# A change to a kernel

A Trainium2 kernel in Tile. Each change is traced through the code before it is run; then its result is given, and at the end why.

## The inputs

From the reference program:

~~~python
D_MODEL = 2048
BATCH = 1
SEQ = 256
DEPTH = 1
N_MEM = 256
MIX_W = D_MODEL // 2
GLA_HEADS = 4
GLA_DV = MIX_W // GLA_HEADS
GLA_DK = GLA_DV // 2
GLA_RANK = 16
GLA_TAU = 16.0
GLA_CHUNK = 64
SB_HEADS = 8
SB_DH = MIX_W // SB_HEADS
SB_BLOCK = 128
MEM_HEADS = 4
MEM_DH = MIX_W // MEM_HEADS
N_BRANCH = 3
D_FF = int(math.ceil(8 * D_MODEL / 3 / 256) * 256)
EPS = 1e-6
SPLIT_SIZES = [
    GLA_HEADS * GLA_DK,
    GLA_HEADS * GLA_DK,
    GLA_HEADS * GLA_DV,
    GLA_HEADS * GLA_DV,
    GLA_RANK,
    SB_HEADS * SB_DH,
    SB_HEADS * SB_DH,
    SB_HEADS * SB_DH,
    MEM_HEADS * MEM_DH,
    N_BRANCH * D_MODEL,
]
IN_W = int(sum(SPLIT_SIZES))
SPLIT_POINTS = [int(p) for p in np.cumsum(SPLIT_SIZES)[:-1]]
kernel_name = "hybrid_gla_stickbreaking_memxattn_gated"
_drawn_inputs = setup_inputs
def setup_inputs(seed: int = 0) -> dict:
    key = jax.random.key(seed)
    ks = jax.random.split(key, 24)
    L, D = DEPTH, D_MODEL
    def w(k, shape, fan_in):
        return jax.random.normal(k, shape, jnp.float32) * (fan_in ** -0.5)
    def gain(k, shape):
        return 1.0 + 0.02 * jax.random.normal(k, shape, jnp.float32)
    return {
        "x": jax.random.normal(ks[0], (BATCH, SEQ, D), jnp.float32),
        "mem": jax.random.normal(ks[1], (BATCH, N_MEM, D), jnp.float32),
        "attn_norm": gain(ks[2], (L, D)),
        "w_in": w(ks[3], (L, D, IN_W), D),
        "gla_w_a2": w(ks[4], (L, GLA_RANK, GLA_HEADS * GLA_DK), GLA_RANK),
        "gla_b_a": 0.1 * jax.random.normal(ks[5], (L, GLA_HEADS * GLA_DK), jnp.float32),
        "gla_out_norm": gain(ks[6], (L, GLA_DV)),
        "w_br_gla": w(ks[7], (L, GLA_HEADS * GLA_DV, D), GLA_HEADS * GLA_DV),
        "sb_q_norm": gain(ks[8], (L, SB_DH)),
        "sb_k_norm": gain(ks[9], (L, SB_DH)),
        "w_br_sb": w(ks[10], (L, SB_HEADS * SB_DH, D), SB_HEADS * SB_DH),
        "mem_norm": gain(ks[11], (L, D)),
        "w_mem_kv": w(ks[12], (L, D, 2 * MEM_HEADS * MEM_DH), D),
        "mem_q_norm": gain(ks[13], (L, MEM_DH)),
        "mem_k_norm": gain(ks[14], (L, MEM_DH)),
        "w_br_mem": w(ks[15], (L, MEM_HEADS * MEM_DH, D), MEM_HEADS * MEM_DH),
        "w_o": w(ks[16], (L, D, D), D),
        "ffn_norm": gain(ks[17], (L, D)),
        "w_gate_up": w(ks[18], (L, D, 2 * D_FF), D),
        "w_down": w(ks[19], (L, D_FF, D), D_FF),
    }
def setup_inputs(seed=0):
    import zlib
    import numpy as np
    out = dict(_drawn_inputs(seed))
    spreads = {}
    factors = {'attn_norm': 3.408,
     'gla_b_a': 4.056,
     'gla_out_norm': 8.0,
     'sb_q_norm': 29.378,
     'sb_k_norm': 25.3,
     'mem_norm': 8.0,
     'mem_q_norm': 8.0,
     'mem_k_norm': 8.0,
     'ffn_norm': 12.112}
    for name, (base, spread) in spreads.items():
        noise = np.random.default_rng([zlib.crc32(name.encode()), seed]).standard_normal(out[name].shape)
        drawn = base * np.exp(spread * noise) if base else spread * noise
        out[name] = __import__('jax').numpy.asarray(drawn.astype(out[name].dtype))
    for name, factor in factors.items():
        out[name] = (out[name] * factor).astype(out[name].dtype)
    return out
~~~

## The kernel

This version passes the check below.

~~~python
from contextlib import ExitStack
import numpy as np
import concourse.bass as bass
import concourse.tile as tile
from concourse import mybir
from concourse._compat import with_exitstack
F32 = mybir.dt.float32
F32R = mybir.dt.float32r
I32 = mybir.dt.int32
AF = mybir.ActivationFunctionType
ALU = mybir.AluOpType
AX = mybir.AxisListType
P = 128
T = 256
D = 2048
KD = D // P
NB = 512
KG = 4
MIX = 1024
GH, GDK, GDV, GR, GC = 4, 128, 256, 16, 64
SH, SD = 8, 128
MH, MD = 4, 256
FF = 5632
EPS = 1e-6
TAU = 16.0
SP = KG
PAD = 96
A_GA = 3072
O_GQ, O_GK, O_GV, O_GR, O_SQ = 0, 512, 1024, 2048, 3072
O_SK, O_SV, O_MQ, O_G = O_SQ + MIX, O_SQ + 2 * MIX, O_SQ + 3 * MIX, O_SQ + 4 * MIX
VECS = {
    "mem_norm": 16,
    "attn_norm": 16,
    "ffn_norm": 16,
    "mem_k_norm": 2,
    "mem_q_norm": 2,
    "gla_out_norm": 2,
    "sb_q_norm": 1,
    "sb_k_norm": 1,
}
C_ID, C_STRICT, C_CAUSAL = 0, P, 2 * P
C_R = 3 * P
R_LATER, R_ONES, R_TRI, R_REST, R_IND = (P * i for i in range(5))
R_W = R_IND + 2
C_W = C_R + R_W
def constants():
    i, j = np.arange(P)[:, None], np.arange(P)[None, :]
    same = (i // GC) == (j // GC)
    blocks = [
        i == j,
        i < j,
        (i <= j) & same,
        i > j,
        np.ones((P, P), bool),
        (i <= j) & same,
        (i > j) & same,
        (i // GC) == np.arange(P // GC)[None, :],
    ]
    scale = [1, 1, 1, 1, 1, 1 / TAU, 1 / TAU, 1 / TAU]
    return np.concatenate([b.astype(np.float32) * np.float32(s) for b, s in zip(blocks, scale)], 1)
@with_exitstack
def trunk(ctx: ExitStack, tc: tile.TileContext, a, out):
    nc = tc.nc
    PS = bass.MemoryType.PSUM
    dve, act, pe = nc.vector, nc.scalar, nc.tensor
    const = ctx.enter_context(tc.tile_pool(name="const", bufs=1))
    IT = 2 * NB
    dram = ctx.enter_context(tc.tile_pool(name="dram", bufs=1, space=bass.MemoryType.DRAM))
    free_raw, splits, turn = [], [], [0]
    def widen(name, raw, w):
        pool = ctx.enter_context(tc.tile_pool(name=name, bufs=1, side="right", reuse_waits="tile"))
        free_raw.extend([(pool, raw)] * raw)
        splits.extend([(pool, w)] * w)
    pad = ctx.enter_context(tc.tile_pool(name="pad", bufs=1, side="right"))
    pad.tile([P, PAD], F32, name="pad")
    widen("ring1", 3, 4)
    small = ctx.enter_context(tc.tile_pool(name="small", bufs=2))
    main = ctx.enter_context(tc.tile_pool(name="main", bufs=1))
    xpool = ctx.enter_context(tc.tile_pool(name="xpool", bufs=1))
    ps = ctx.enter_context(tc.tile_pool(name="ps", bufs=4, space=PS))
    def acc():
        return ps.tile([P, NB], F32, tag="acc", name="acc", bufs=4)
    def tmp():
        return ps.tile([P, NB], F32, tag="tmp", name="tmp", bufs=4)
    background = []
    def step():
        while background:
            try:
                return next(background[0])
            except StopIteration:
                background.pop(0)
    def flush():
        while background:
            step()
    def pipelined(stages, n, gap):
        for r in range(n + gap * (len(stages) - 1)):
            for i in reversed(range(len(stages))):
                j = r - gap * i
                if 0 <= j < n:
                    stages[i](j)
                    yield
    def split(hi, lo, src, scale=None):
        if scale is None:
            act.copy(hi, src)
            dve.tensor_tensor(lo, src, hi.bitcast(F32), op=ALU.subtract)
        else:
            act.activation(hi, src, AF.Copy, scale=scale)
            dve.scalar_tensor_tensor(lo, src, scale, hi.bitcast(F32), op0=ALU.mult, op1=ALU.subtract)
    def rsqrt_mean(ss, n, width):
        m = small.tile([P, width], F32, name="rs_m", bufs=4)
        dve.tensor_scalar(m[:], ss, 1.0 / n, EPS, op0=ALU.mult, op1=ALU.add)
        h = small.tile([P, width], I32, name="rs_h", bufs=4)
        dve.tensor_scalar(h[:], m[:].bitcast(I32), 1, None, op0=ALU.logical_shift_right)
        yi = small.tile([P, width], I32, name="rs_i", bufs=4)
        dve.tensor_scalar(yi[:], h[:], float(0x5F3759DF), -1.0, op0=ALU.subtract, op1=ALU.mult)
        y = yi[:].bitcast(F32)
        for k in range(4):
            t = small.tile([P, width], F32, name="rs_t", bufs=4)
            dve.scalar_tensor_tensor(t[:], y, -0.5, y, op0=ALU.mult, op1=ALU.mult)
            dve.tensor_tensor(t[:], t[:], m[:], op=ALU.mult)
            yn = small.tile([P, width], F32, name=f"rs_y{k}", bufs=4)
            dve.scalar_tensor_tensor(yn[:], t[:], 1.5, y, op0=ALU.add, op1=ALU.mult)
            y = yn[:]
        return y
    def loads():
        slot = free_raw.pop(0)
        buf = slot[0].tile([P, KG, NB], F32, tag="raw", name="raw", bufs=slot[1])
        return buf, lambda: free_raw.append(slot)
    def parts():
        turn[0] += 1
        pool, n = splits[turn[0] % len(splits)]
        return [pool.tile([P, IT], F32R, tag=f"w{x}", name=f"w{x}", bufs=n) for x in "hl"]
    def piece():
        return kit.tile([P, NB], F32, tag="cv", name="cv", bufs=8)
    def gemm(xs, w, c0, row0=0, first=(), load=nc.sync.dma_start):
        o = [acc() for _ in range(2)]
        nk = len(xs)
        sizes = list(first)
        sizes += [min(KG, nk - k) for k in range(sum(sizes), nk, KG)]
        k0 = 0
        for n in sizes:
            xp = [x() if callable(x) else x for x in xs[k0 : k0 + n]]
            raw, done = loads()
            r0 = row0 + k0
            load(raw[:, :n], w[c0 // NB, :, r0 : r0 + n])
            for g in range(0, n, 2):
                m = min(2, n - g)
                wh, wl = (x[:].rearrange("p (k n) -> p k n", k=2) for x in parts())
                split(wh[:, :m], wl[:, :m], raw[:, g : g + m])
                if g + m == n:
                    done()
                for t in range(2):
                    s = slice(t * P, (t + 1) * P)
                    for j in range(m):
                        xh, xl = xp[g + j]
                        k = k0 + g + j
                        pe.matmul(o[t][:], xh[:, s], wh[:, j], start=k == 0, stop=False)
                        pe.matmul(o[t][:], xh[:, s], wl[:, j], start=False, stop=False)
                        pe.matmul(o[t][:], xl[:, s], wh[:, j], start=False, stop=k == nk - 1)
                step()
            k0 += n
        return o
    def sgemm(xs, forms, w, blks, p, row0=0, late=False):
        nk = len(xs)
        o = {(t, j): acc() for t in range(2) for j in range(2)}
        x0, x1 = tmp(), tmp()
        c, q, loaded, begun = {}, {}, {}, set()
        def load(j, k):
            raw, done = loads()
            n = min(KG, nk - k)
            nc.sync.dma_start(raw[:, :n], w[blks[j], :, row0 + k : row0 + k + n])
            return raw, done
        def mm(dst, xp, wh, wl, last):
            xh, xl = xp
            pe.matmul(dst[:], xh, wh, start=id(dst) not in begun, stop=False, skip_group_check=True)
            begun.add(id(dst))
            pe.matmul(dst[:], xh, wl, start=False, stop=False, skip_group_check=True)
            pe.matmul(dst[:], xl, wh, start=False, stop=last, skip_group_check=True)
        def half(raw, g):
            wh, wl = (x[:].rearrange("p (k n) -> p k n", k=2) for x in parts())
            split(wh, wl, raw[:, g : g + 2])
            return wh, wl
        def prod(dst, left, b, last, *sums):
            for g in range(0, p, 2):
                for to, of in sums:
                    x, y = (q[i][0][:, g : g + 2] for i in (to, of))
                    dve.tensor_tensor(x, x, y, op=ALU.add)
                wh, wl = half(q[b][0], g)
                for i in range(2):
                    mm(dst, left[g + i], wh[:, i], wl[:, i], last and g + i == p - 1)
                step()
        def single(h, t):
            return [[x[:, t * P : (t + 1) * P] for x in xs[h * SP + i]] for i in range(SP)]
        def formed(f):
            return [[x[:, f, i] for x in forms] for i in range(SP)]
        def put(at, *src):
            if late or at[0]:
                c[at] = piece()
                dst = c[at][:]
            else:
                dst = o[at][:]
                begun.add(id(o[at]))
            if len(src) == 1:
                act.copy(dst, src[0][:])
            else:
                dve.tensor_tensor(dst, src[0][:], src[1][:], op=ALU.subtract)
        def fetch(i, j, k):
            q[i] = load(j, k)
            loaded.update({(j, k + g): (q[i][0], g, None) for g in range(p, SP, 2)})
        def p1():
            fetch(21, 0, SP)
            prod(x0, single(1, 0), 21, False)
            put((0, 0), x0)
        def p2(last):
            fetch(11, 0, 0)
            prod(o[0, 0], single(0, 0), 11, last)
        def p3(last):
            if 12 not in q:
                fetch(12, 1, 0)
            prod(o[0, 1], formed(0), 12, last)
        def q4(last):
            prod(o[1, 0], single(0, 1), 11, last, (11, 21))
        def p5():
            fetch(22, 1, SP)
            prod(x1, formed(1), 21, True, (21, 22))
            c["p5"] = piece()
            act.copy(c["p5"][:], x1[:])
        def p6():
            if 12 not in q:
                fetch(12, 1, 0)
            nc.gpsimd.dma_start(q[22][0][:, :p], q[12][0][:, :p], accum_op=ALU.add)
            prod(x0, formed(2), 21, False, (21, 12))
            put((0, 1), c["p5"], x0)
        def p7():
            prod(x0, formed(3), 22, True)
            put((1, 0), x0)
            put((1, 1), c["p5"], x0)
        def rest(j, k, last):
            if (j, k) not in loaded:
                raw, done = load(j, k)
                loaded.update({(j, k + g): (raw, g, done if g or k + 2 == nk else None) for g in (0, 2)})
            raw, g, done = loaded[j, k]
            wh, wl = half(raw, g)
            if done:
                done()
            for t in range(2):
                for i in range(2):
                    xp = [x[:, t * P : (t + 1) * P] for x in xs[k + i]]
                    mm(o[t, j], xp, wh[:, i], wl[:, i], (t, j) in last and i == 1)
            step()
        r0, r1 = ([(rest, j, k) for k in range(2 * SP, nk, 2)] for j in range(2))
        l21, l22, l11, l12 = (
            [(rest, j, k + g) for g in range(p, SP, 2)] for j, k in ((0, SP), (1, SP), (0, 0), (1, 0))
        )
        a, b, e, f, g, h, i = ((x,) for x in (p1, p2, p3, q4, p5, p6, p7))
        if late:
            seq = [a, *l21, b, *l11, *r0, *r1[:1], (flush,), g, *l22, *r1[1:2], h, e, *l12, *r1[2:3], i, f, *r1[3:]]
        elif p == SP:
            seq = [a, g, *r0[:2], h, *r0[2:], e, *r1[:2], i, b, *r1[2:3], f, *r1[3:]]
        else:
            seq = [a, *l21, g, *r0[:2], h, *r0[2:], e, *l12, *r1[:1], i, *l22, b, *l11, *r1[1:3], f, *r1[3:]]
        uses = {21: [a, g, h, f, *l21], 22: [g, h, i, *l22], 11: [b, f, *l11], 12: [h, e, *l12]}
        into = {p2: [(0, 0)], p3: [(0, 1)], q4: [(1, 0)]}
        todo = [into.get(x[0], [(t, x[1]) for t in range(2)] if len(x) > 1 else []) for x in seq]
        gone = []
        for n, (what, *args) in enumerate(seq):
            left = {at for later in todo[n + 1 :] for at in later}
            last = [at for at in todo[n] if at not in left]
            what(*args, *([last] if args else [bool(last)] if what in into else []))
            for x, by in uses.items():
                if (what, *args) in by and not any(y in by for y in seq[n + 1 :]):
                    q[x][1]()
            for j in range(2):
                if j not in gone and (p7,) not in seq[n + 1 :] and not {(0, j), (1, j)} & left:
                    gone.append(j)
                    def result(t, j=j):
                        if (t, j) in c:
                            dve.tensor_tensor(c[t, j][:], o[t, j][:], c[t, j][:], op=ALU.add)
                            return c[t, j][:]
                        return o[t, j][:]
                    yield j, result
    def make_forms(parts, place):
        def add(dst, a, b, op=ALU.add):
            dve.tensor_tensor(dst, a, b, op=op)
        def make():
            a = {}
            for k in range(2):
                for i in range(2):
                    at = piece()
                    a[i, k] = at[:].rearrange("p (k t) -> p k t", k=SP)
                    n = 0
                    for h, l in parts:
                        m = h.shape[1]
                        lo, hi = max(k * SP, n), min((k + 1) * SP, n + m)
                        if lo < hi:
                            add(
                                a[i, k][:, lo - k * SP : hi - k * SP],
                                *(x[:, lo - n : hi - n, i * P : (i + 1) * P].bitcast(F32) for x in (h, l)),
                            )
                        n += m
                yield
            a11, a12, a21, a22 = a[0, 0], a[0, 1], a[1, 0], a[1, 1]
            add(a21, a22, a21, ALU.subtract)
            add(a22, a12, a22, ALU.subtract)
            add(a12, a21, a12, ALU.subtract)
            add(a11, a11, a12)
            yield
            for f, s in enumerate((a11, a21, a12, a22)):
                split(place[0][:, f], place[1][:, f], s)
                if f % 2:
                    yield
        background.append(make())
        return place
    def transpose(dst, src):
        pe.transpose(dst, src, ident)
    def load_T(tiles, src, gain, stage):
        have, at = set(), []
        for h, l in tiles:
            at += [(h[:, k], l[:, k]) for k in range(h.shape[1])]
        def chunk(k):
            if k not in have:
                g, G = (k, 1) if k < 2 else (k // 2 * 2, 2)
                have.update(range(g, g + G))
                r = stage.tile([P, 2, T], F32, name="xraw", tag="xraw", bufs=6)
                (nc.scalar if g == 0 and src is a["memT"] else nc.sync).dma_start(
                    r[:, :G], src[g * P : (g + G) * P, :].rearrange("(g p) t -> p g t", p=P)
                )
                if g == 0 and src is a["memT"]:
                    first()
                for j in range(G):
                    split(*at[g + j], r[:, j], gain[:, g + j : g + j + 1])
            return at[k]
        return [lambda k=k: chunk(k) for k in range(KD)]
    def token_rstd(name, src, r, n):
        ss = const.tile([P, 2], F32, name=f"{name}_ss")
        for t in range(2):
            raw, done = loads()
            x = raw[:].rearrange("p g n -> p (g n)")
            nc.sync.dma_start(x, src[t * P : (t + 1) * P, :])
            act.activation(x, x, AF.Square, accum_out=ss[:, t : t + 1])
            done()
            yield
        y = rsqrt_mean(ss[:], D, 2)
        dve.tensor_copy(r[:], y)
        dve.tensor_scalar(n[:], y, -1.0, None, op0=ALU.mult)
    def evac(dst, o, rstd):
        for t in range(2):
            act.activation(dst[:, t], o[t][:], AF.Copy, scale=rstd[:, t : t + 1])
    def project(dst, xs, w, c0, rstd):
        for n in range(0, MIX, NB):
            evac(dst[:, :, n : n + NB], gemm(xs, w, c0 + n), rstd)
    def normed_T(dst, src, heads, dim, gain, scratch):
        ss = small.tile([P, 2, heads], F32, name="hn_ss")
        for t in range(2):
            for n in range(0, MIX, NB):
                sq = scratch()
                act.activation(sq[:], src[:, t, n : n + NB], AF.Square)
                dve.tensor_reduce(
                    ss[:, t, n // dim : (n + NB) // dim],
                    sq[:].rearrange("p (h d) -> p h d", d=dim),
                    axis=AX.X,
                    op=ALU.add,
                )
            yield
        y = rsqrt_mean(ss[:].rearrange("p t h -> p (t h)"), dim, 2 * heads)
        for t in range(2):
            v = src[:, t].rearrange("p (h d) -> p h d", h=heads)
            dve.tensor_tensor(
                v, v, y[:, t * heads : (t + 1) * heads].unsqueeze(2).to_broadcast([P, heads, dim]), op=ALU.mult
            )
            yield
        yield
        e = dim // P
        for c in range(0, 8, 2 * e):
            for q in range(e):
                p = tmp()
                for i in range(2):
                    ch = c + q + i * e
                    for t in range(2):
                        transpose(p[:, i * T + t * P : i * T + (t + 1) * P], src[:, t, ch * P : (ch + 1) * P])
                d = dst[:, c + q : c + q + e + 1 : e, :]
                dve.tensor_scalar(
                    d, p[:].rearrange("p (c t) -> p c t", c=2), gain[:, q : q + 1], None, op0=ALU.mult
                )
                yield
    w_in, w_kv = a["w_in"], a["w_mem_kv"]
    vecs = const.tile([P, sum(VECS.values())], F32, name="vecs")
    def first():
        nc.scalar.dma_start(vecs[:], a["vecs"])
        act.preload_act_table_set("natural_log_exp_and_others")
    gain, i = {}, 0
    for n, cols in VECS.items():
        gain[n] = vecs[:, i : i + cols]
        i += cols
    g_mem, g_attn, g_ffn = gain["mem_norm"], gain["attn_norm"], gain["ffn_norm"]
    g_mk, g_mq, g_sk = gain["mem_k_norm"], gain["mem_q_norm"], gain["sb_k_norm"]
    g_gla = gain["gla_out_norm"]
    opool = tc.alloc_tile_pool(name="opool", bufs=2)
    sec = tc.alloc_tile_pool(name="sec", bufs=1)
    def section(name, tag):
        return sec.tile([P, 2, MIX], F32, tag=tag, name=name)
    def pair(name):
        t = main.tile([P, 2, 2, MIX], F32, tag="resid", name=name)
        return t[:, 0], t[:, 1]
    def chunks(t):
        return t.rearrange("p a b -> p (a b)").rearrange("p (c t) -> p c t", c=8)
    mk, mkT = section("mk", "a"), chunks(section("mkT", "b")[:])
    mv, mqT = pair("mv_mqT")
    mqT = chunks(mqT)
    mempool = tc.alloc_tile_pool(name="mempool", bufs=2)
    zeros = mempool.tile([P, NB], mybir.dt.bfloat16, name="zeros", bufs=1)
    dve.memset(zeros[:], 0.0)
    idle = tmp()
    for _ in range(8):
        pe.matmul(idle[:], zeros[:, :P], zeros[:], start=True, stop=True)
    def outT():
        return [opool.tile([P, 8, T], F32R, tag=f"o{x}", name=f"o{x}") for x in "hl"]
    mems = load_T([outT(), outT()], a["memT"], g_mem, mempool)
    cst = const.tile([P, C_R], F32, name="cst")
    cr = const.tile([P, R_W], F32R, name="cr")
    r_mem, nr_mem, r_x, nr_x = (const.tile([P, 2], F32, name=n) for n in ("r_mem", "nr_mem", "r_x", "nr_x"))
    def load_consts():
        raw, done = loads()
        r = raw[:].rearrange("p g n -> p (g n)")
        nc.sync.dma_start(r[:, :C_W], a["consts"])
        act.copy(cst[:], r[:, :C_R])
        act.copy(cr[:], r[:, C_R:C_W])
        done()
        yield
    o = gemm(mems, w_kv, 0, first=(1, 1, 2))
    ident = cst[:, C_ID : C_ID + P]
    strict = cst[:, C_STRICT : C_STRICT + P]
    causal = cst[:, C_CAUSAL : C_CAUSAL + P]
    xtiles = [xpool.tile([P, KD, T], F32R, name=f"xT{x}", tag=f"xT{x}") for x in "hl"]
    xs = load_T([xtiles], a["xT"], g_attn, mempool)
    ind = cr[:, R_IND : R_IND + 2]
    later, ones, tri, rest = (cr[:, i : i + P] for i in (R_LATER, R_ONES, R_TRI, R_REST))
    g_sqs = const.tile([P, 1], F32, name="g_sqs")
    dve.tensor_scalar(g_sqs[:], gain["sb_q_norm"], SD**-0.5, None, op0=ALU.mult)
    background += [token_rstd("mem", a["mem"], r_mem, nr_mem), load_consts()]
    o1 = gemm(mems, w_kv, NB)
    flush()
    evac(mk[:, :, :NB], o, r_mem)
    evac(mk[:, :, NB:], o1, r_mem)
    def load_x():
        for k in range(0, KD, 2):
            xs[k]()
            yield
    background.append(normed_T(mkT, mk, MH, MD, g_mk, lambda: mempool.tile([P, NB], F32, name="hn_sq", tag="hn")))
    background.append(load_x())
    background.append(token_rstd("x", a["x"], r_x, nr_x))
    project(mv, mems, w_kv, MIX, r_mem)
    flush()
    xs = [x() for x in xs]
    mempool.release()
    att = tc.alloc_tile_pool(name="att", bufs=2)
    def ring(tag, bufs, dtype=F32):
        return att.tile([P, NB], dtype, tag=tag, name=tag, bufs=bufs)
    def ra():
        return ring("ra", 4)
    def rb():
        return ring("rb", 2)
    def rc():
        return ring("rc", 2, F32R)
    def rd():
        return ring("rd", 2, F32R)
    o_mem = outT()
    m_pr, m_prT = {}, {}
    def m_scores(h):
        s = tmp()
        sv = s[:].rearrange("p (t m) -> p t m", t=2)
        for t in range(2):
            for e in range(2):
                c = 2 * h + e
                pe.matmul(sv[:, t], mqT[:, c, t * P : (t + 1) * P], mkT[:, c, :], start=e == 0, stop=e == 1)
        mx = small.tile([P, 2], F32, name="mx")
        dve.tensor_reduce(mx[:], sv, axis=AX.X, op=ALU.max)
        dve.tensor_scalar(mx[:], mx[:], -(MD**-0.5), None, op0=ALU.mult)
        m_pr[h] = pr = ra()[:].rearrange("p (a b) -> p a b", a=2)
        sm = small.tile([P, 2], F32, name="sm")
        for t in range(2):
            act.activation(
                pr[:, t], sv[:, t], AF.Exp, bias=mx[:, t : t + 1], scale=MD**-0.5, accum_out=sm[:, t : t + 1]
            )
        dve.reciprocal(sm[:], sm[:])
        for t in range(2):
            dve.tensor_scalar(pr[:, t], pr[:, t], sm[:, t : t + 1], None, op0=ALU.mult)
    def m_turn(h):
        pr = m_pr.pop(h)
        pt = tmp()
        for m in range(2):
            for t in range(2):
                transpose(pt[:, m * T + t * P : m * T + (t + 1) * P], pr[:, t, m * P : (m + 1) * P])
        m_prT[h] = prT = rb()[:].rearrange("p (a b) -> p a b", a=2)
        act.copy(prT.rearrange("p m t -> p (m t)"), pt[:])
    def m_out(h):
        prT = m_prT.pop(h)
        o = tmp()
        for e in range(2):
            for m in range(2):
                pe.matmul(
                    o[:, e * T : (e + 1) * T],
                    mv[:, m, h * MD + e * P : h * MD + (e + 1) * P],
                    prT[:, m],
                    start=m == 0,
                    stop=m == 1,
                )
        split(*(x[:, 2 * h : 2 * h + 2].rearrange("p c t -> p (c t)") for x in o_mem), o[:])
    mq = section("mq", "d")
    project(mq, xs, w_in, O_MQ, r_x)
    background.append(normed_T(mqT, mq, MH, MD, g_mq, ra))
    background.append(pipelined((m_scores, m_turn, m_out), MH, 1))
    sq = section("sq", "a")
    project(sq, xs, w_in, O_SQ, r_x)
    sk = section("sk", "d")
    sqT = None
    evac(sk[:, :, :NB], gemm(xs, w_in, O_SK), r_x)
    flush()
    skT, sv_ = pair("skT_sv")
    skT = chunks(skT)
    sqT = chunks(section("sqT", "b")[:])
    background.append(normed_T(sqT, sq, SH, SD, g_sqs, ra))
    evac(sk[:, :, NB:], gemm(xs, w_in, O_SK + NB), r_x)
    background.append(normed_T(skT, sk, SH, SD, g_sk, ra))
    project(sv_, xs, w_in, O_SV, r_x)
    o_sb = outT()
    W = 3 * P
    def diagonal(x):
        return x[:, :W].rearrange("p (b q) -> p b q", b=3)[:, 0:3:2, :]
    strict2 = strict.unsqueeze(1).to_broadcast([P, 2, P])
    s_l, s_n = {}, {}
    def s_scores(h):
        z = tmp()
        pe.matmul(z[:, 0:T], skT[:, h, 0:P], sqT[:, h, :], start=True, stop=True)
        pe.matmul(z[:, T:W], skT[:, h, P:T], sqT[:, h, P:T], start=True, stop=True)
        s_l[h] = ls = ra()
        act.activation(ls[:, :W], z[:, :W], AF.Abs)
        act.activation(ls[:, :W], ls[:, :W], AF.Exp, scale=-1.0)
        act.activation(ls[:, :W], ls[:, :W], AF.Ln, bias=1.0)
        nl = rb()
        dve.scalar_tensor_tensor(nl[:, :W], z[:, :W], 0.0, ls[:, :W], op0=ALU.max, op1=ALU.add)
        dve.scalar_tensor_tensor(ls[:, :W], z[:, :W], 0.0, ls[:, :W], op0=ALU.min, op1=ALU.subtract)
        dve.tensor_tensor(diagonal(nl), diagonal(nl), strict2, op=ALU.mult)
        s_n[h] = nh, nlo = rc(), rd()
        split(nh[:, :W], nlo[:, :W], nl[:, :W])
    def s_rest(h):
        ls = s_l[h]
        r = tmp()
        for i, n in enumerate(s_n.pop(h)):
            pe.matmul(r[:, :W], later, n[:, :W], start=i == 0, stop=False)
            pe.matmul(r[:, P:T], ones, n[:, T:W], start=False, stop=i == 1)
        dve.tensor_tensor(ls[:, :W], ls[:, :W], r[:, :W], op=ALU.subtract)
        act.activation(ls[:, :W], ls[:, :W], AF.Exp)
        dve.tensor_tensor(diagonal(ls), diagonal(ls), strict2, op=ALU.mult)
    def s_out(h):
        ls = s_l.pop(h)
        o = tmp()
        pe.matmul(o[:, 0:T], sv_[:, 0, h * SD : (h + 1) * SD], ls[:, 0:T], start=True, stop=False)
        pe.matmul(o[:, P:T], sv_[:, 1, h * SD : (h + 1) * SD], ls[:, T:W], start=False, stop=True)
        split(o_sb[0][:, h], o_sb[1][:, h], o[:, :T])
    flush()
    background.append(pipelined((s_scores, s_rest, s_out), SH, 1))
    gqk, gv = section("gqk", "a"), section("gv", "d")
    project(gqk, xs, w_in, O_GQ, r_x)
    project(gv, xs, w_in, O_GV, r_x)
    a2 = att.tile([GR, 512], F32, name="a2", bufs=1)
    nc.scalar.dma_start(a2[:], a["gla_w_a2"])
    ba = att.tile([P, 512], F32, name="ba", bufs=1)
    nc.scalar.dma_start(ba[:], a["gla_b_a"])
    raw, done = loads()
    raw = raw[:].rearrange("p g n -> p (g n)").rearrange("p (k n) -> p k n", k=KD)
    nc.sync.dma_start(raw, a["w_ga"])
    p = tmp()
    for k0 in range(0, KD, 8):
        hi, lo = (x[:].rearrange("p (k n) -> p k n", k=8) for x in parts())
        split(hi, lo, raw[:, k0 : k0 + 8])
        if k0 == 8:
            done()
        for j in range(8):
            xh, xl = xs[k0 + j]
            pe.matmul(p[:, :T], hi[:, j], xh, start=k0 + j == 0, stop=False)
            pe.matmul(p[:, :T], hi[:, j], xl, start=False, stop=False)
            pe.matmul(p[:, :T], lo[:, j], xh, start=False, stop=k0 + j == KD - 1)
    gaT = att.tile([GR, T], F32, name="gaT", bufs=1)
    dve.tensor_copy(gaT[:], p[:GR, :T])
    flush()
    def sigmoid(dst, o, t, table):
        if table:
            act.activation(dst, o, AF.Sigmoid, scale=r_x[:, t : t + 1])
        else:
            act.activation(dst, o, AF.Exp, scale=nr_x[:, t : t + 1])
            dve.tensor_scalar(dst, dst, 3e38, None, op0=ALU.min)
            act.activation(dst, dst, AF.Ln, bias=1.0)
            act.activation(dst, dst, AF.Exp, scale=-1.0)
    def gate():
        return att.tile([P, NB], F32, tag="sg", name="sg", bufs=2)[:]
    S = [att.tile([P, GDV], F32, name=f"S{h}", bufs=1) for h in range(GH)]
    o_gla, g_og = [], []
    causal4 = causal.bitcast(I32).unsqueeze(1).to_broadcast([P, GH, P])
    gr = section("gr", "b")
    def gla():
        for t in range(2):
            u = tmp()
            pe.matmul(u[:], gaT[:, t * P : (t + 1) * P], a2[:], start=True, stop=True)
            ls = ra()
            dve.scalar_tensor_tensor(ls[:], u[:], r_x[:, t : t + 1], ba[:], op0=ALU.mult, op1=ALU.add)
            e = rb()
            act.activation(e[:], ls[:], AF.Abs)
            act.activation(e[:], e[:], AF.Exp, scale=-1.0)
            act.activation(e[:], e[:], AF.Ln, bias=1.0)
            dve.scalar_tensor_tensor(ls[:], ls[:], 0.0, e[:], op0=ALU.min, op1=ALU.subtract)
            lh, ll = rc(), rd()
            split(lh[:], ll[:], ls[:])
            yield
            yield
            yield
            b, bl, dc = tmp(), tmp(), tmp()
            for dst, w in ((b, tri), (bl, rest)):
                pe.matmul(dst[:], w, lh[:], start=True, stop=False)
                pe.matmul(dst[:], w, ll[:], start=False, stop=True)
            for h in range(GH):
                for i, l in enumerate((lh, ll)):
                    pe.matmul(
                        dc[:, 2 * h : 2 * h + 2], l[:, h * GDK : (h + 1) * GDK], ind, start=i == 0, stop=i == 1
                    )
            qe, ke, kd = ra(), ra(), ra()
            act.activation(qe[:], b[:], AF.Exp)
            act.activation(ke[:], b[:], AF.Exp, scale=-1.0)
            act.activation(kd[:], bl[:], AF.Exp)
            dec = small.tile([P, 2 * GH], F32, name="g_dec")
            act.activation(dec[:], dc[:, : 2 * GH], AF.Exp)
            dve.scalar_tensor_tensor(qe[:], gqk[:, t, :512], GDK**-0.5, qe[:], op0=ALU.mult, op1=ALU.mult)
            dve.tensor_tensor(ke[:], gqk[:, t, 512:], ke[:], op=ALU.mult)
            dve.tensor_tensor(kd[:], gqk[:, t, 512:], kd[:], op=ALU.mult)
            yield
            yield
            turned = []
            for src in (qe, ke):
                p = tmp()
                for h in range(GH):
                    transpose(p[:, h * P : (h + 1) * P], src[:, h * GDK : (h + 1) * GDK])
                turned.append(rb()[:].rearrange("p (h t) -> p h t", h=GH))
                dve.tensor_copy(turned[-1].rearrange("p h t -> p (h t)"), p[:])
                yield
            qeT, keT = turned
            yield
            p = tmp()
            for h in range(GH):
                pe.matmul(p[:, h * P : (h + 1) * P], keT[:, h], qeT[:, h], start=True, stop=True)
            sT = ra()[:].rearrange("p (h t) -> p h t", h=GH)
            nc.gpsimd.memset(sT, 0.0)
            dve.copy_predicated(sT, causal4, p[:].rearrange("p (h t) -> p h t", h=GH))
            yield
            yield
            og = opool.tile([P, GH, GDV], F32, name="g_og", tag="g_og")
            ss = small.tile([P, GH], F32, name="g_ss")
            o = [tmp(), tmp()]
            ov = [o[h // 2][:, h % 2 * GDV : (h % 2 + 1) * GDV] for h in range(GH)]
            vh = [gv[:, t, h * GDV : (h + 1) * GDV] for h in range(GH)]
            for c in range(2):
                s = slice(c * GC, (c + 1) * GC)
                for h in range(GH):
                    if c == 0:
                        pe.matmul(ov[h], sT[:, h], vh[h], start=h % 2 == 0, stop=False, skip_group_check=True)
                    if (t, c) != (0, 0):
                        pe.matmul(ov[h][s], qeT[:, h, s], S[h][:], start=False, stop=c == 1, skip_group_check=True)
                if (t, c) != (1, 1):
                    d = [tmp(), tmp()]
                    for h in range(GH):
                        dh = d[h // 2][:, h % 2 * GDV : (h % 2 + 1) * GDV]
                        pe.matmul(dh, kd[s, h * GDK : (h + 1) * GDK], vh[h][s], start=True, stop=True)
                        if (t, c) == (0, 0):
                            dve.tensor_copy(S[h][:], dh)
                        else:
                            f = dec[:, 2 * h + c : 2 * h + c + 1]
                            dve.scalar_tensor_tensor(S[h][:], S[h][:], f, dh, op0=ALU.mult, op1=ALU.add)
                    yield
                    yield
            for h in range(GH):
                act.activation(og[:, h], ov[h], AF.Square, accum_out=ss[:, h : h + 1])
                dve.tensor_copy(og[:, h], ov[h])
            y = rsqrt_mean(ss[:], GDV, GH)
            yield
            dve.tensor_tensor(og[:], og[:], y.unsqueeze(2).to_broadcast([P, GH, GDV]), op=ALU.mult)
            yield
            ogf = og[:].rearrange("p h d -> p (h d)")
            dve.tensor_tensor(ogf, ogf, gr[:, t], op=ALU.mult)
            yield
            g_og.append(ogf)
    def gla_T():
        o_gla.extend(outT())
        for t, ogf in enumerate(g_og):
            for c in range(0, 8, 4):
                for e_ in range(2):
                    p = tmp()
                    for q in range(2):
                        ch = c + e_ + 2 * q
                        transpose(p[:, q * P : (q + 1) * P], ogf[:, ch * P : (ch + 1) * P])
                    split(
                        *(x[:, c + e_ : c + e_ + 3 : 2, t * P : (t + 1) * P] for x in o_gla),
                        p[:, :T].rearrange("p (c t) -> p c t", c=2),
                        g_gla[:, e_ : e_ + 1],
                    )
                    yield
    for n in range(0, MIX, NB):
        o = gemm(xs, w_in, O_GR + n)
        if n == 0:
            background.append(gla())
        for t in range(2):
            sg = gate()
            sigmoid(sg, o[t][:], t, False)
            v = gr[:, t, n : n + NB]
            act.activation(v, o[t][:], AF.Copy, scale=r_x[:, t : t + 1])
            dve.tensor_tensor(v, v, sg, op=ALU.mult)
    def to_chunks(src, n, hi, lo, gain):
        yield
        for c in range(0, 4, 2):
            p = tmp()
            for q in range(2):
                for t in range(2):
                    i = n + (c + q) * P
                    transpose(p[:, q * T + t * P : q * T + (t + 1) * P], src[t][:, i : i + P])
            if gain is None:
                split(*(x[:, c : c + 2].rearrange("p c t -> p (c t)") for x in (hi, lo)), p[:])
            else:
                for q in range(2):
                    i = n // P + c + q
                    split(hi[:, c + q], lo[:, c + q], p[:, q * T : (q + 1) * T], gain[:, i : i + 1])
            yield
    merged = main.tile([P, 2, D], F32, name="merged", tag="resid")
    def merge(g, y, n, first):
        for t in range(2):
            m = merged[:, t, n : n + NB]
            if first:
                dve.tensor_tensor(m, y[t][:], g[t], op=ALU.mult)
            else:
                dve.tensor_tensor(g[t], y[t][:], g[t], op=ALU.mult)
                dve.tensor_tensor(m, m, g[t], op=ALU.add)
    def pairs(t):
        return [(t[0][:, k], t[1][:, k]) for k in range(8)]
    xo = pairs(o_mem)
    for n in range(0, D, NB):
        g = gemm(xs, w_in, O_G + n)
        sg = [gate() for _ in range(2)]
        for t in range(2):
            sigmoid(sg[t], g[t][:], t, False)
        merge(sg, gemm(xo, a["w_br_mem"], n), n, True)
    flush()
    att.release()
    sec.release()
    widen("ring2", 2, 1)
    kit = mrg = tc.alloc_tile_pool(name="mrg", bufs=1, reuse_waits="tile")
    def form_tiles(name):
        return [kit.tile([P, 4, SP, P], F32R, name=f"{name}{x}", bufs=1) for x in "hl"]
    sx = make_forms([xtiles], form_tiles("sx"))
    background.append(gla_T())
    tm, later_on = [], []
    for b, w_br in ((1, "w_br_sb"), (0, "w_br_gla")):
        if b == 0:
            flush()
        xo = pairs((o_gla, o_sb)[b])
        for n0 in range(0, D, 2 * NB):
            gs = []
            k = (b * D + n0) // NB
            for _, result in sgemm(xs, sx, a["w_gate"], (k, k + 1), 4, late=b == 1 and n0 == 0):
                gs.append([piece()[:] for t in range(2)])
                for t in range(2):
                    act.activation(gs[-1][t], result(t), AF.Sigmoid, scale=r_x[:, t : t + 1])
            if b == 0 and n0 > 0:
                sm_ = make_forms(tm[:1], form_tiles("sx"))
            for n, g in zip((n0, n0 + NB), gs):
                merge(g, gemm(xo, a[w_br], n), n, False)
                if b == 0:
                    if n == n0:
                        tm.append(outT())
                    part = [x[:, n // NB % 2 * 4 : n // NB % 2 * 4 + 4] for x in tm[-1]]
                    (background if len(tm) == 1 else later_on).append(
                        to_chunks([merged[:, t] for t in range(2)], n, *part, None)
                    )
    background += later_on
    ms = pairs(tm[0]) + pairs(tm[1])
    hh = xpool.tile([P, KD, T], F32R, name="hh", tag="xTh")
    hl = xpool.tile([P, KD, T], F32R, name="hl", tag="xTl")
    x2 = None
    x2d = dram.tile([P, 2, D], F32, name="x2d")
    ss = small.tile([P, 2, 4], F32, name="x2_ss", bufs=1)
    for n0 in range(0, D, 2 * NB):
        xr = []
        for n in (n0, n0 + NB):
            xr.append(opool.tile([P, 2, NB], F32, name="xr", tag="g_og"))
            nc.sync.dma_start(xr[-1][:], a["x"][:, n : n + NB].rearrange("(t p) n -> p t n", p=P))
        for j, result in sgemm(ms, sm_, a["w_o"], (n0 // NB, n0 // NB + 1), 4, late=n0 == 0):
            if x2 is None:
                x2 = main.tile([P, 2, D], F32, name="x2", tag="resid")
            n = n0 + j * NB
            for t in range(2):
                v = x2[:, t, n : n + NB]
                dve.tensor_tensor(v, result(t), xr[j][:, t], op=ALU.add)
                act.activation(xr[j][:, t], v, AF.Square, accum_out=ss[:, t, n // NB : n // NB + 1])
                nc.gpsimd.dma_start(x2d[:, t, n : n + NB], v)
            k = n // P
            background.append(
                to_chunks([x2[:, t] for t in range(2)], n, hh[:, k : k + 4], hl[:, k : k + 4], g_ffn)
            )
    hs = [(hh[:, k], hl[:, k]) for k in range(KD)]
    s2 = small.tile([P, 2], F32, name="s2")
    dve.tensor_reduce(s2[:], ss[:], axis=AX.X, op=ALU.add)
    r2 = const.tile([P, 2], F32, name="r2")
    dve.tensor_copy(r2[:], rsqrt_mean(s2[:], D, 2))
    mrg.release()
    opool.release()
    kit = ctx.enter_context(tc.tile_pool(name="ffn", bufs=1, reuse_waits="tile"))
    widen("ring3", 0, 1)
    sf = make_forms([(hh, hl)], form_tiles("sf"))
    NF = FF // NB
    for part in (range(0, 4), range(4, 8), range(8, NF)):
        fs, tiles = [], []
        for i in part:
            for j, result in sgemm(hs, sf, a["w_gate_up"], (i, NF + i), 4, late=i == 0):
                if j == 0:
                    g = [piece()[:] for t in range(2)]
                    for t in range(2):
                        act.activation(g[t], result(t), AF.Silu, scale=r2[:, t : t + 1])
                    continue
                u = [piece()[:] for t in range(2)]
                for t in range(2):
                    dve.scalar_tensor_tensor(u[t], result(t), r2[:, t : t + 1], g[t], op0=ALU.mult, op1=ALU.mult)
            f = [kit.tile([P, 4, T], F32R, name=f"f{x}", bufs=4) for x in "hl"]
            background.append(to_chunks(u, 0, *f, None))
            tiles.append(f)
            fs += [(f[0][:, k], f[1][:, k]) for k in range(4)]
            if len(tiles) == 2:
                sd = main.tile([P, 2, 4, SP, P], F32R, name="sd", tag="resid")
                sd = make_forms(tiles, [sd[:, 0], sd[:, 1]])
        final = part[-1] == NF - 1
        if final:
            x2s = [kit.tile([P, D], F32, tag=f"sf{x}", name="x2s", bufs=1) for x in "hl"]
            for t in range(2):
                nc.gpsimd.dma_start(x2s[t][:], x2d[:, t])
        def stored(n, result, width=NB):
            for t in range(2):
                for c in range(0, NB, width):
                    v = x2s[t][:, n + c : n + c + width]
                    dve.tensor_tensor(v, v, result(t)[:, c : c + width], op=ALU.add)
                    nc.sync.dma_start(out[t * P : (t + 1) * P, n + c : n + c + width], v)
        for n0 in range(0, D, 2 * NB):
            if final and n0 > 0:
                for n in (n0, n0 + NB):
                    o = gemm(fs, a["w_down"], n, row0=4 * part[0])
                    stored(n, lambda t: o[t], NB // 2 if n + NB == D else NB)
                continue
            blks = (n0 // NB, n0 // NB + 1)
            for j, result in sgemm(fs, sd, a["w_down"], blks, 4, row0=4 * part[0]):
                n = n0 + j * NB
                if final:
                    stored(n, result)
                    continue
                for t in range(2):
                    v = piece()
                    act.copy(v[:], result(t))
                    nc.gpsimd.dma_start(x2d[:, t, n : n + NB], v[:], accum_op=ALU.add)
def kernel(**inputs):
    import concourse.bacc as bacc
    from concourse.bass_utils import run_bass_kernel_spmd
    def cols(v):
        return np.ascontiguousarray(v.reshape(-1, P).T)
    v = {k: np.asarray(x)[0] for k, x in inputs.items()}
    arrays = {
        "x": v["x"],
        "xT": np.ascontiguousarray(v["x"].T),
        "mem": v["mem"],
        "memT": np.ascontiguousarray(v["mem"].T),
        "gla_b_a": np.ascontiguousarray(np.broadcast_to(v["gla_b_a"], (P, v["gla_b_a"].size))),
        "consts": constants(),
    }
    def tiled(w):
        k, n = w.shape
        return np.ascontiguousarray(w.reshape(k // P, P, n // NB, NB).transpose(2, 1, 0, 3))
    w = v["w_in"]
    arrays["w_ga"] = np.ascontiguousarray(w[:, A_GA : A_GA + P].reshape(KD, P, P).transpose(1, 0, 2))
    w = np.concatenate([w[:, :A_GA], w[:, A_GA + GR :]], 1)
    arrays["w_in"] = tiled(np.concatenate([w[:, :O_G], w[:, O_G + 2 * D :]], 1))
    arrays["w_gate"] = tiled(w[:, O_G : O_G + 2 * D])
    arrays["gla_w_a2"] = v["gla_w_a2"]
    arrays["vecs"] = np.concatenate([cols(v[n]) for n in VECS], 1)
    for n in ("w_mem_kv", "w_br_gla", "w_br_sb", "w_br_mem"):
        arrays[n] = tiled(v[n])
    arrays["w_o"] = tiled(v["w_o"])
    arrays["w_gate_up"] = tiled(v["w_gate_up"])
    arrays["w_down"] = tiled(v["w_down"])
    nc = bacc.Bacc("TRN2", target_bir_lowering=False, num_devices=1, dynamic_dma_scratch_size=2048)
    a = {
        n: nc.dram_tensor(f"in_{n}", x.shape, mybir.dt.from_np(x.dtype), kind="ExternalInput").ap()
        for n, x in arrays.items()
    }
    out = nc.dram_tensor("out", (T, D), F32, kind="ExternalOutput").ap()
    with tile.TileContext(nc) as tc:
        trunk(tc, a, out)
    r = run_bass_kernel_spmd(nc, [{f"in_{n}": x for n, x in arrays.items()}], core_ids=[0])
    return r.results[0]["out"][None]
~~~

## The check

Each version is built for the chip and then run in the instruction-level simulator with its race detector on. The run must end, and the outputs must be finite and agree with the reference within bounds. A version can fail by a data race, a semaphore race, a deadlock, NaN or inf, wrong values, a read of memory that it has not written, or a refusal by the build. The simulator fills memory that was never written with NaN and refuses most reads of bytes that still belong to an earlier tile. Tile gives a tile its slot at its first write; tiles of one tag take their slots in the order in which the code first writes them, while other ready work may be reordered; a deadlock over slots is found when the kernel is built.

## Change 1, to the kernel above

~~~diff
--- before.py
+++ after.py
@@ -82,7 +82,7 @@
         return ps.tile([P, NB], F32, tag="acc", name="acc", bufs=4)
     def tmp():
         return ps.tile([P, NB], F32, tag="tmp", name="tmp", bufs=4)
-    background = []
+    background, making = [], set()
     def step():
         while background:
             try:
@@ -193,6 +193,9 @@
             return [[x[:, t * P : (t + 1) * P] for x in xs[h * SP + i]] for i in range(SP)]
         def formed(f):
             return [[x[:, f, i] for x in forms] for i in range(SP)]
+        def made():
+            while id(forms) in making:
+                step()
         def put(at, *src):
             if late or at[0]:
                 c[at] = piece()
@@ -254,7 +257,7 @@
         )
         a, b, e, f, g, h, i = ((x,) for x in (p1, p2, p3, q4, p5, p6, p7))
         if late:
-            seq = [a, *l21, b, *l11, *r0, *r1[:1], (flush,), g, *l22, *r1[1:2], h, e, *l12, *r1[2:3], i, f, *r1[3:]]
+            seq = [a, *l21, b, *l11, *r0, *r1[:1], (made,), g, *l22, *r1[1:2], h, e, *l12, *r1[2:3], i, f, *r1[3:]]
         elif p == SP:
             seq = [a, g, *r0[:2], h, *r0[2:], e, *r1[:2], i, b, *r1[2:3], f, *r1[3:]]
         else:
@@ -298,17 +301,20 @@
                                 *(x[:, lo - n : hi - n, i * P : (i + 1) * P].bitcast(F32) for x in (h, l)),
                             )
                         n += m
+                    yield
+            a11, a12, a21, a22 = a[0, 0], a[0, 1], a[1, 0], a[1, 1]
+            for f, dst, x, y, op in (
+                (1, a21, a22, a21, ALU.subtract),
+                (3, a22, a12, a22, ALU.subtract),
+                (2, a12, a21, a12, ALU.subtract),
+                (0, a11, a11, a12, ALU.add),
+            ):
+                add(dst, x, y, op)
                 yield
-            a11, a12, a21, a22 = a[0, 0], a[0, 1], a[1, 0], a[1, 1]
-            add(a21, a22, a21, ALU.subtract)
-            add(a22, a12, a22, ALU.subtract)
-            add(a12, a21, a12, ALU.subtract)
-            add(a11, a11, a12)
-            yield
-            for f, s in enumerate((a11, a21, a12, a22)):
-                split(place[0][:, f], place[1][:, f], s)
-                if f % 2:
-                    yield
+                split(place[0][:, f], place[1][:, f], dst)
+                yield
+            making.remove(id(place))
+        making.add(id(place))
         background.append(make())
         return place
     def transpose(dst, src):
@@ -748,7 +754,7 @@
     flush()
     att.release()
     sec.release()
-    widen("ring2", 2, 1)
+    widen("ring2", 3, 1)
     kit = mrg = tc.alloc_tile_pool(name="mrg", bufs=1, reuse_waits="tile")
     def form_tiles(name):
         return [kit.tile([P, 4, SP, P], F32R, name=f"{name}{x}", bufs=1) for x in "hl"]
@@ -777,7 +783,7 @@
                     (background if len(tm) == 1 else later_on).append(
                         to_chunks([merged[:, t] for t in range(2)], n, *part, None)
                     )
-    background += later_on
+    background[:0] = later_on
     ms = pairs(tm[0]) + pairs(tm[1])
     hh = xpool.tile([P, KD, T], F32R, name="hh", tag="xTh")
     hl = xpool.tile([P, KD, T], F32R, name="hl", tag="xTl")
@@ -789,7 +795,7 @@
         for n in (n0, n0 + NB):
             xr.append(opool.tile([P, 2, NB], F32, name="xr", tag="g_og"))
             nc.sync.dma_start(xr[-1][:], a["x"][:, n : n + NB].rearrange("(t p) n -> p t n", p=P))
-        for j, result in sgemm(ms, sm_, a["w_o"], (n0 // NB, n0 // NB + 1), 4, late=n0 == 0):
+        for j, result in sgemm(ms, sm_, a["w_o"], (n0 // NB, n0 // NB + 1), 2, late=n0 == 0):
             if x2 is None:
                 x2 = main.tile([P, 2, D], F32, name="x2", tag="resid")
             n = n0 + j * NB
@@ -816,7 +822,7 @@
     for part in (range(0, 4), range(4, 8), range(8, NF)):
         fs, tiles = [], []
         for i in part:
-            for j, result in sgemm(hs, sf, a["w_gate_up"], (i, NF + i), 4, late=i == 0):
+            for j, result in sgemm(hs, sf, a["w_gate_up"], (i, NF + i), 4 if i else 2, late=i == 0):
                 if j == 0:
                     g = [piece()[:] for t in range(2)]
                     for t in range(2):
~~~

### Trace

1. Hunks in order.
 - `background, making = [], set()` adds a Python set.
 - `made()` steps the queue while `id(forms)` is in `making`.
 - The late `seq` replaces `(flush,)` by `(made,)`.
 - `make()` now yields per piece, then adds and splits one form at a time. It touches tag `cv` and the form tiles.
 - `widen("ring2", 3, 1)` adds one 8 KiB raw slot.
 - `background[:0] = later_on` puts the `tm[1]` transposes at the queue head.
 - The `w_o` sgemms take `p=2`, and so does the `w_gate_up` sgemm at `i == 0`.

2. Does `made` find its key? `make_forms` adds `id(place)` and returns `place`. The callers pass that same list as `forms` (`sx`, `sm_`, `sf`, `sd`), so the ids match while it lives. `making.remove` runs after the last yield, so on the 13th `next`. `step` then meets StopIteration, pops, and goes on to the next generator. The loop ends; the key is never left behind with an empty queue. `(made,)` has no args and is not in `into`, so it is called bare.

3. Are the forms equal to the old ones? Old: a21=a22-a21, a22=a12-a22, a12=a21-a12, a11=a11+a12. New tuple order is 1, 3, 2, 0 with the same operands. a22 reads the original a12, a12 reads the new a21, and a11 reads the new a12. Each `dst` goes to `place[..][:, f]` with f = 1, 3, 2, 0, which matches the old enumeration (a11, a21, a12, a22). No form is altered after its split, since each `dst` is written once. Values agree.

4. What did `flush` drain that `made` leaves? In the first late sgemm (`sx`) the queue is make (12 yields), then `gla_T` (8). With p=4 the steps before `made` are a 2, b 2, r0 4, r1 1 = 9; `made` drains the rest, and `gla_T` may be unfinished. Its product `o_gla` is taken by `pairs((o_gla, o_sb)[b])` at b=0, behind `if b == 0: flush()`. It reads `g_og` in `opool`, `ident` and `g_gla`, none in the released `att` or `sec`. Its `outT()` slots still precede `tm[0]`. Closed by that flush.

5. Does the `w_o` sgemm read `tm[1]` before it is written? After the last two gemms (4 steps each), make has passed 8 of 12 yields. `later_on` then stands in front: two generators with 3 yields each, the first yield empty. Late p=2 steps: a 1 (empty), l21 2 (chunks 0,1), b 3 (chunks 2,3), l11 4 (empty). r0[0] reads `ms[8:10]`, chunks 0,1: written. Its step 5 writes 4,5; r0[1] reads 2,3, and step 6 writes 6,7. r0[2] reads 4,5 and r0[3] reads 6,7. All are written first. The remaining make yields touch only pieces and place, so being overtaken is harmless, and `made` completes them before `g` reads `formed(1)`.

6. Same question for `hh`, `hl` at FFN start, where no flush stands. The second `w_o` sgemm yields j=0 at f, runs r1[3] (one step: the empty yield of k=8..11), then j=1 appends k=12..15. FFN late p=2: a writes 8,9 after its product on 4,5; l21 writes 10,11; b is empty; l11 writes 12,13; r0[0] reads 8,9 and its step writes 14,15. r0[1..3] read 10..15 afterwards. Chunks 0..7 were done in the 18 or so steps of the preceding sgemm. Order holds with one step to spare.

7. Does slower making hurt `sd`, whose sgemm is not late and has no `made`? In the shortest part, range(8, 11), `sd` is queued after i=9 behind one to_chunks (3 yields). The i=10 sgemm gives 2+2+2+2+2+2+2+2+2+1+2+1 = 22 steps, against 3+12 = 15. Forms are traced complete before `w_down`. The third f tile needs 3 steps, and a, g give 4 before r0[0]. Closed.

8. p=2 takes new paths. `fetch` records `(j, k+2)` from the already loaded four-row tile: l21 is (0,6), l11 (0,2), l22 (1,6), l12 (1,2). In both sequences each follows its fetch (a, b, g, h). Sums in `prod` and the GpSimd accumulate touch `[:, :p]` or g<2 only, so rows 2..3 stay plain weights. Products use k 0,1 with 4,5; rest covers 2,3,6,7 for both t and both j. Every row is counted once. `uses` holds the l-lists, so `q[22][1]()` comes after l22 and i.

9. PSUM starts under p=2. Not late: `put((0, 0), x0)` writes `o[0,0]` from ScalarE and marks it begun; l21 then accumulates with start=False. The Trainium skill says engine writes leave has_written bits alone, so bits from the bank's previous full 128x512 matmul decide, and these are set. `o[1,0]` gets start=True in l21, `o[0,1]` is put in h before e, and `o[1,1]` starts in l12. Late: puts go to pieces and l21 starts both j=0 banks. The `last` list is computed from `seq`, so stops fall on the final product.

10. Raw slots: late p=2 holds 21, 11, 22, 12 or an r1 tile, peak 4 of 6; the else order also peaks at 4. `free_raw.pop(0)` never meets an empty list. Pieces: make 4 plus c(0,0), then at most 5 `c` pieces once make's readers are traced; with `sd`, make 4 plus `p5` and earlier `u` stay within 8. tmp: x0, x1 and one transient of 4. No slot cycle appears.

11. Space in bytes per partition. const about 4096, pad 384, ring1 57344, small about 2528, main 16384, xpool 32768, opool 40960: 154464. ring2 is now 32768 and mrg 16384+16384, giving 220000. FFN: 154464-40960+32768+8192+65536 = 220000. The old att phase is 154464+24576+33792 = 212832. The Trainium skill gives 224 KiB active less a 16 KiB scratch by default; the kernel asks `dynamic_dma_scratch_size=2048`, and 229376-2048 = 227328 leaves about 7,200. If that argument did not shrink the carveout, about 212,800 would be exceeded; its printed value points to the larger limit.

12. Weighing: ordering, forms, bits and slots all close. The riskiest new access is the read of `hh` chunks 8..15 in the p=2 sgemm with fewer steps ahead; the step count in step 6 closes it, as step 5 does for `tm[1]`. The remaining doubt is the 8 KiB growth against the exact space limit. The forecast is that the version passes.

Verdict before the run: it passes the check (chance of passing: 79 in 100).

### Result

The version passed the check. It also gave the right result on a Trainium2 chip.

## Why change 1 passed

A near version read memory that it had not written, or went out of bounds:

~~~text
RuntimeError: Attempt to read data for sbuf tensor oh_6557 (id: 1076) accessed memory that's potentially conflicting with
  - oh_4831 (line 423, id: 782)
~~~

From that version to this one:

~~~diff
--- before.py
+++ after.py
@@ -784,5 +784,5 @@
                         to_chunks([merged[:, t] for t in range(2)], n, *part, None)
                     )
-    background += later_on
+    background[:0] = later_on
     ms = pairs(tm[0]) + pairs(tm[1])
     hh = xpool.tile([P, KD, T], F32R, name="hh", tag="xTh")
~~~

The order could most easily break where the first `w_o` product reads `tm[1]`. One edit uses up the steps before that read. `make()` now takes 12 yields, and the two gemms after `sm_ = make_forms(...)` give only 8 steps, so 4 are left. With `p=2`, each of `a`, `l21`, `b` and `l11` steps once, so `r0[0]` reads `ms[8]` and `ms[9]` (chunks 0 and 1 of `tm[1]`) after 4 steps. The count was also 4 with `p=4`, where `a` and `b` step twice each and `l21` and `l11` are empty, so the change of `p` does not move this read.

`background[:0] = later_on` keeps it right. The two `to_chunks` go ahead of the unfinished `make()`: step 2 writes chunks 0 and 1, step 3 writes 2 and 3, step 5 writes 4 and 5, and step 6 writes 6 and 7. `(made,)` later completes the forms before `p5` reads `formed(1)`.

The near version has `background += later_on`. There the 4 steps all go to `make()`, and `r0[0]` reads chunks that no line has written. Its message refuses a read of one `oh` tile over an older `oh`. These are likely `tm[1]`'s high part and the tile that held the slot before, likely `o_gla`'s. In the kernel before the change, `make()` had 5 yields, which the 8 gemm steps used up, so appending was safe.

The rule, that traced order must put the write before the read, comes from the code and the message.

The trace in hindsight. Step 5 decided it: it counts the four steps before `r0[0]` and finds the transposes in front.

Step 6 is false in "with one step to spare": `hh` chunks 12,13 are written in step 4 and read after step 6, and 14,15 in step 5 and read after step 7, so two steps are spare.

Step 12 is false in "The riskiest new access is the read of `hh` chunks 8..15": `tm[1]` chunks 4..7 are written in steps 5 and 6 and read after steps 6 and 7, one step spare. It is false also in "with fewer steps ahead": with `p=4` the late sequence gave the same 4 steps before `r0[0]`, two in `a` and two in `b`.

The pass settles step 11's doubt: by its sums the phases need 220000 bytes, above about 212,800, so the smaller scratch argument does enlarge the space.

To carry over. When a background generator gains yields, or a product gets fewer steps before its first read, recount which queued writer each step reaches before that read, including the order in which generators stand in the queue.
